# A change to a kernel

A Trainium2 kernel in Tile. Each change is traced through the code before it is run; then its result is given, and at the end why.

## The inputs

From the reference program:

~~~python
D_MODEL = 1024
BATCH = 1
SEQ = 256
DEPTH = 2
HEAD_DIM = 64
A_HEADS = 6
A_KV_HEADS = 2
B_HEADS = 6
C_HEADS = 4
C_KV_HEADS = 2
MIX_WIDTH = HEAD_DIM * (A_HEADS + B_HEADS + C_HEADS)
PROJ_WIDTHS = (A_HEADS * HEAD_DIM, A_KV_HEADS * HEAD_DIM, A_KV_HEADS * HEAD_DIM,
               B_HEADS * HEAD_DIM, B_HEADS * HEAD_DIM, B_HEADS * HEAD_DIM,
               C_HEADS * HEAD_DIM, C_KV_HEADS * HEAD_DIM, C_KV_HEADS * HEAD_DIM)
PROJ_WIDTH = sum(PROJ_WIDTHS)
ROPE_THETA = 10000.0
GRID_W = 64
Q_BLOCK = 128
DILATED_PATTERNS = ((128, 1), (512, 4), (2048, 16))
LOCAL_HALF_WINDOW = 128
LOCAL_BLOCK = 128
PEER_HEADS = 8
N_KEYS = 128
N_EXPERTS = N_KEYS * N_KEYS
PEER_TOPK = 16
PEER_DK = 128
PEER_CHUNK = 128
NORM_EPS = 1e-6
NEG_INF = -1e30
ATTN_SCALE = HEAD_DIM ** -0.5
kernel_name = "hybrid_parallel_heads_peer_encoder"
_drawn_inputs = setup_inputs
def setup_inputs(seed: int = 0) -> dict:
    key = jax.random.key(seed)
    ks = jax.random.split(key, 12)
    f32 = jnp.float32
    nrm = lambda k, shape: jax.random.normal(k, shape, dtype=f32)
    return {
        "x": nrm(ks[0], (BATCH, SEQ, D_MODEL)),
        "attn_norm": 1.0 + 0.02 * nrm(ks[1], (DEPTH, D_MODEL)),
        "w_in": nrm(ks[2], (DEPTH, D_MODEL, PROJ_WIDTH)) * D_MODEL ** -0.5,
        "qk_gain": 1.0 + 0.02 * nrm(ks[3], (DEPTH, 3, 2, HEAD_DIM)),
        "sink_logits": 0.5 * nrm(ks[4], (DEPTH, C_HEADS)),
        "out_norm": 1.0 + 0.02 * nrm(ks[5], (DEPTH, MIX_WIDTH)),
        "w_out": nrm(ks[6], (DEPTH, MIX_WIDTH, D_MODEL)) * MIX_WIDTH ** -0.5,
        "ffn_norm": 1.0 + 0.02 * nrm(ks[7], (DEPTH, D_MODEL)),
        "peer_wq": nrm(ks[8], (DEPTH, D_MODEL, PEER_HEADS * PEER_DK)) * D_MODEL ** -0.5,
        "peer_keys": nrm(ks[9], (DEPTH, PEER_HEADS, 2, N_KEYS, PEER_DK // 2)) * (PEER_DK // 2) ** -0.5,
        "peer_u": nrm(ks[10], (DEPTH, N_EXPERTS, D_MODEL)) * D_MODEL ** -0.5,
        "peer_v": nrm(ks[11], (DEPTH, N_EXPERTS, D_MODEL)) * PEER_HEADS ** -0.5,
    }
def setup_inputs(seed=0):
    import zlib
    import numpy as np
    out = dict(_drawn_inputs(seed))
    spreads = {}
    factors = {'sink_logits': 8.0}
    for name, (base, spread) in spreads.items():
        noise = np.random.default_rng([zlib.crc32(name.encode()), seed]).standard_normal(out[name].shape)
        drawn = base * np.exp(spread * noise) if base else spread * noise
        out[name] = __import__('jax').numpy.asarray(drawn.astype(out[name].dtype))
    for name, factor in factors.items():
        out[name] = (out[name] * factor).astype(out[name].dtype)
    return out
~~~

## The kernel

This version passes the check below. Parts that the changes do not touch are left out, as marked.

~~~python
import math
from contextlib import ExitStack
import concourse.bass as bass
import concourse.tile as tile
from concourse import mybir
from concourse._compat import with_exitstack
F32 = mybir.dt.float32
I32 = mybir.dt.int32
BF = mybir.dt.bfloat16
U32 = mybir.dt.uint32
AF = mybir.ActivationFunctionType
OP = mybir.AluOpType
# ... lines 13 to 22 stand in the diff
C_ID = 0
C_IO = 128
C_BB = 144
C_BC = 656
C_TAB = 1168
C_END = 1680
class Meter:
    def __init__(self, engine, base, column):
        self.engine, self.base, self.column, self.spent = engine, base, column, 0.0
    def __getattr__(self, name):
        f = getattr(self.engine, name)
        def issue(*args, **kw):
            n = 0
            for a in (*args, *kw.values()):
                shape = getattr(a, "shape", None)
                if shape is not None:
                    n = max(n, math.prod(shape[1:]))
            self.spent += self.base + self.column * n
            return f(*args, **kw)
# ... lines 42 to 50 stand in the diff
    cp = ctx.enter_context(tc.tile_pool(name="cp", bufs=1))
# ... lines 52 to 58 stand in the diff
    def slab(name):
        return wp.tile([128, 2048], F32, tag="w8", name=name)
    def bank(tag, name):
        return pa.tile([128, 512], F32, tag=tag, name=name)
# ... lines 63 to 85 stand in the diff
        for i in tiles:
            t = slab(f"{name}{l}_{i}")
            for z in range(parts):
                cs = slice(z * (2048 // parts), (z + 1) * (2048 // parts))
                nc.sync.dma_start(t[:, cs], src[l, i, :, cs])
            dst.setdefault(l, []).append(t)
    def w_kv(l, k, c0, n):
        if n == 256:
            return WKV[l][2].rearrange("p (k c) -> p k c", k=8)[:, k, :]
        i = (0 if c0 == 0 else 3) + k // 4
        return WKV[l][i].rearrange("p (k c) -> p k c", k=4)[:, k % 4, :]
    def w_qi(l, k, c):
        return WQI[l][2 * c + k // 4].rearrange("p (k c) -> p k c", k=4)[:, k % 4, :]
    def w_o(l, m, z):
# ... lines 100 to 126 stand in the diff
        h = sp.tile([128, n], F32, tag="rs_h", name=f"{name}_h")
        r = sp.tile([128, n], F32, tag=tag, name=f"{name}_r")
        dve.tensor_scalar(t, a.bitcast(I32), 1, None, OP.logical_shift_right)
        dve.tensor_scalar(h, a, -0.5, None, OP.mult)
        dve.tensor_scalar(t, t, -1.0, float(0x5F3759DF), OP.mult, OP.add)
        src = t.bitcast(F32)
        for _ in range(3):
            if n == 1:
                dve.scalar_tensor_tensor(out=w, in0=src, scalar=h[:, 0:1], in1=src, op0=OP.mult, op1=OP.mult)
            else:
                dve.tensor_tensor(out=w, in0=src, in1=src, op=OP.mult)
                dve.tensor_tensor(out=w, in0=w, in1=h, op=OP.mult)
            dve.scalar_tensor_tensor(out=r, in0=w, scalar=1.5, in1=src, op0=OP.add, op1=OP.mult)
            src = r
        return r
    def rms_of(src, name, tag="rs_r"):
        sq = big(f"{name}_sq")
        ss = sp.tile([128, 2], F32, tag="ss", name=f"{name}_ss")
# ... lines 145 to 159 stand in the diff
    def norm_h(l, b):
        h = big(f"hT{l}{b}")
        HT[l, b] = h.rearrange("p (k t) -> p k t", k=8)
        def ev(j0, m, p):
# ... lines 164 to 172 stand in the diff
        t2 = big(f"{name}_t2")
        a1 = t1[:, :nh * 64].rearrange("p (h d) -> p h d", d=64)
# ... lines 175 to 192 stand in the diff
                for z in range(2):
# ... lines 194 to 202 stand in the diff
    def proj_kv(l, b, pieces=KCH):
        if (l, b) not in KRAW:
# ... lines 205 to 255 stand in the diff
        if p < 6:
            return 1, [(2 * (p - 3) + s, 2 + 2 * (p - 3) + s) for s in range(2)]
        return 2, [(p - 6 + 2 * s, 8 + s) for s in range(2)]
    KTILE = [0, 0, 0, 1, 2, 3, 4, 4]
    H2, H2T = {}, {}
    GROUPS = ((0, 3), (3, 6), (6, 8))
# ... lines 262 to 272 stand in the diff
                pr = 2 * g + i
                for s in range(2):
                    pe.matmul(SC[g][s][:, i * 256:(i + 1) * 256], QT[s * 64:(s + 1) * 64, pr, :],
                                     KT[s * 64:(s + 1) * 64, KTILE[pr], :], start=True, stop=True)
        def softmax(g):
            P = PR[g] = big(f"P{l}{b}{g}").rearrange("p (j k) -> p j k", j=4)
            m = sp.tile([128, 4], F32, tag="am", name=f"m{l}{b}{g}")
            nm = sp.tile([128, 4], F32, tag="anm", name=f"nm{l}{b}{g}")
            ls = sp.tile([128, 4], F32, tag="als", name=f"l{l}{b}{g}")
            src = {}
            for i in range(2):
                kind, _ = pair_info(2 * g + i)
                for s in range(2):
                    j = 2 * i + s
                    sv = SC[g][s][:, i * 256:(i + 1) * 256]
# ... lines 288 to 298 left out
            dve.tensor_scalar(nm, m, -1.0, None, OP.mult)
            for j in range(4):
                nc.scalar.activation(P[:, j, :], src[j], AF.Exp, bias=nm[:, j:j + 1], scale=1.0,
                                     accum_out=ls[:, j:j + 1])
            es = None
            if g == 3:
                es = sp.tile([128, 4], F32, tag="aes", name=f"es{l}{b}")
                dve.tensor_tensor(out=es, in0=SK, in1=nm, op=OP.add)
                nc.scalar.activation(es, es, AF.Exp)
            SM[g] = ls, es
        def divide(g):
            P = PR[g]
            ls, es = SM[g]
# ... lines 312 to 326 stand in the diff
            hds = []
            for i in range(2):
                kind, hd = pair_info(2 * g + i)
                hds += [(h % 2, 3 * kind + h // 2, vh, 2 * i + s) for s, (h, vh) in enumerate(hd)]
            lo = [a for a in hds if a[0] == 0]
            hi = [a for a in hds if a[0] == 1]
            for pair in zip(lo, hi):
                for t in range(2):
                    for o, mt, vh, j in pair:
# ... lines 336 to 342 stand in the diff
                if a >= e:
                    continue
                src = mix[a // 4][:, a % 4:a % 4 + e - a, :]
                dve.tensor_tensor(out=mT[:, a:e, :], in0=src,
# ... lines 347 to 445 stand in the diff
        EF[l, b] = sp.tile([128, 128], F32, tag="ef", name=f"ef{l}{b}", bufs=1)
        GATE[l, b] = sp.tile([128, 8, 16], F32, tag="gate", name=f"gate{l}{b}")
# ... lines 448 to 487 stand in the diff
        pos = sp.tile([128, 2, 16], U32, tag="rpos", name=f"rpos{nm}")[:, :n]
        FX = {}
        for hh in range(n):
            yield from top16(*[(val[:, p, hh, :], idx[:, p, hh, :], sS[:, p, hh * 128:(hh + 1) * 128], scr[:, p, :])
                               for p in range(2)])
            FX[hh] = sp.tile([128, 2, 16, 16], BF, tag="fx", name=f"fx{nm}{hh}")
            for p in range(2):
                nc.scalar.activation(FX[hh][:, p], idx[:, p, hh, :].unsqueeze(2).to_broadcast([128, 16, 16]),
                                     AF.Copy, scale=128.0 if p == 0 else 1.0)
            c = sp.tile([128, 112], F32, tag="rc", name=f"rc{nm}{hh}")
            dve.tensor_tensor(out=c[:, :64].rearrange("p (a b) -> p a b", a=4),
                                    in0=val[:, 0, hh, 0:4].unsqueeze(2).to_broadcast([128, 4, 16]),
                                    in1=val[:, 1, hh, :].unsqueeze(1).to_broadcast([128, 4, 16]), op=OP.add)
# ... lines 501 to 507 stand in the diff
        aw = sp.tile([128, 2, 16], F32, tag="aw", name=f"aw{nm}")[:, :n]
        ab = sp.tile([128, 2, 2, 16], BF, tag="ab", name=f"ab{nm}")[:, :, :n]
# ... lines 510 to 551 stand in the diff
        t = ROW[l, b, s] = slab(f"uv{l}{b}{s}")
        nc.gpsimd.indirect_dma_start(out=t, out_offset=None, in_=uv_rows[l],
                                     in_offset=bass.IndirectOffsetOnAxis(ap=EI[l, b, s // 16][:, s % 16:s % 16 + 1], axis=0))
    def dots(l, b, s):
        t = ROW[l, b, s]
        nc.vector.scalar_tensor_tensor(out=t[:, :1024], in0=t[:, :1024], scalar=1.0, in1=H2[l, b], op0=OP.mult,
# ... lines 558 to 576 stand in the diff
            dve.tensor_tensor(out=xs, in0=xs, in1=ACC[l, b][z], op=OP.add)
            if l == L - 1:
                nc.sync.dma_start(out[b * 128:(b + 1) * 128, z * 512:(z + 1) * 512], xs)
# ... lines 580 to 607 stand in the diff
    nc.sync.dma_start(GA, gains[0])
# ... lines 609 to 697 stand in the diff
    p = np.arange(128)
    con = np.zeros((128, C_END), np.float32)
# ... lines 700 to 704 left out
    tab = np.zeros((128, 2, 4, 64), np.float32)
# ... lines 706 to 731 left out
def kernel(x, attn_norm, w_in, qk_gain, sink_logits, out_norm, w_out, ffn_norm, peer_wq, peer_keys,
# ... lines 733 to 736 left out
    A = [np.asarray(t) for t in (x, attn_norm, w_in, qk_gain, sink_logits, out_norm, w_out, ffn_norm,
                                 peer_wq, peer_keys, peer_u, peer_v)]
    x, attn_norm, w_in, qk_gain, sink_logits, out_norm, w_out, ffn_norm, peer_wq, peer_keys, peer_u, peer_v = A
    L = w_in.shape[0]
# ... lines 741 to 748 left out
    wkv = np.concatenate([ka, kb, kc, va, vb, vc], axis=2)
    wkv = np.concatenate([slabs(wkv[:, :, :512], 512, 4), slabs(wkv[:, :, 512:768], 256, 8),
                          slabs(wkv[:, :, 768:], 512, 4)], axis=1)
    wqi = slabs(np.concatenate([heads(qa, [0, 3, 1, 4, 2, 5]), qb, heads(qc, [0, 2, 1, 3])], axis=2), 512, 4)
    uv = [np.concatenate([peer_u[l], peer_v[l]], axis=1) for l in range(2)]
    keys = peer_keys.transpose(0, 2, 4, 1, 3).reshape(L, 128, 8, 128)
    gains = np.concatenate([attn_norm.reshape(L, 8, 128).transpose(0, 2, 1),
                            out_norm.reshape(L, 8, 128).transpose(0, 2, 1),
                            ffn_norm.reshape(L, 8, 128).transpose(0, 2, 1)], axis=2)
    e = np.arange(64)
    swA, sw1 = e ^ 16, e ^ 32
    g = qk_gain.reshape(L, 6, 64)
    gs = np.concatenate([g[:, 0:2][:, :, swA], g[:, 2:][:, :, sw1]], axis=1)
    qkg = np.concatenate([g, gs], axis=1).reshape(L, 768)
# ... lines 763 to 769 stand in the diff
    for name, a in arrays.items():
        a = np.ascontiguousarray(a)
        feeds[f"in_{name}_dram"] = a
        args.append(nc.dram_tensor(f"in_{name}_dram", a.shape, mybir.dt.from_np(a.dtype), kind="ExternalInput").ap())
    args.append(nc.dram_tensor("out_0_dram", (256, 1024), F32, kind="ExternalOutput").ap())
# ... lines 775 to 778 left out
~~~

## The check

Each version is built for the chip and then run in the instruction-level simulator with its race detector on. The run must end, and the outputs must be finite and agree with the reference within bounds. A version can fail by a data race, a semaphore race, a deadlock, NaN or inf, wrong values, a read of memory that it has not written, or a refusal by the build. The simulator fills memory that was never written with NaN and refuses most reads of bytes that still belong to an earlier tile. Tile gives a tile its slot at its first write; tiles of one tag take their slots in the order in which the code first writes them, while other ready work may be reordered; a deadlock over slots is found when the kernel is built.

## Change 1, to the kernel above

~~~diff
--- before.py
+++ after.py
@@ -13,10 +13,11 @@
 AX = mybir.AxisListType
 PSUM = bass.MemoryType.PSUM
 NEG = -3.0e38
-N8 = 15
+N8 = 16
+N4 = 10
+NPS = 6
 DVE_SHARE = 1.15
-PE_SHARE = 0.72
-N4 = 9
+PE_SHARE = 0.70
 EPS = 1e-6
 NKV = 1280
 NK = 640
@@ -42,9 +43,9 @@
         return issue
 @with_exitstack
 def tile_trunk(ctx: ExitStack, tc: tile.TileContext, x, wkv, wq_in, w_out, wq, keys, uv0, uv1,
-               cons, qkg, sinks, gains, ffn_gain, out):
+               cons, qkg, sinks, gains, out):
     nc = tc.nc
-    dve = Meter(nc.vector, 0.09, 1 / 960)
+    dve = Meter(nc.vector, 0.15, 1 / 960)
     pe = Meter(nc.tensor, 0.0, 4 / 2400)
     L = wkv.shape[0]
     ctx.enter_context(tc.manual_schedule())
@@ -52,7 +53,7 @@
     wp = ctx.enter_context(tc.tile_pool(name="wp", bufs=N8))
     t4 = ctx.enter_context(tc.tile_pool(name="t4", bufs=N4))
     sp = ctx.enter_context(tc.tile_pool(name="sp", bufs=2))
-    pp = ctx.enter_context(tc.tile_pool(name="pp", bufs=4, space=PSUM))
+    pp = ctx.enter_context(tc.tile_pool(name="pp", bufs=NPS, space=PSUM))
     pa = ctx.enter_context(tc.tile_pool(name="pa", bufs=1, space=PSUM))
     def big(name):
         return t4.tile([128, 1024], F32, tag="t4", name=name)
@@ -63,23 +64,20 @@
     def ps(name):
         return pp.tile([128, 512], F32, tag="ps", name=name)
     X = cp.tile([128, 2, 1024], F32, name="X")
-    CON = cp.tile([128, C_END - C_BB], F32, name="CON")
+    CON = cp.tile([128, C_TAB - C_BB], F32, name="CON")
     CI = cp.tile([128, C_BB], F32, name="CI")
     ident = CI[:, C_ID:C_ID + 128]
     iota = CI[:, C_IO:C_IO + 16]
     biasB = CON[:, 0:512].rearrange("p (b k) -> p b k", b=2)
     biasC = CON[:, 512:1024].rearrange("p (b k) -> p b k", b=2)
-    tab = CON[:, 1024:1536].rearrange("p (b t d) -> p b t d", b=2, t=4)
     iox = cp.tile([128, 16, 16], BF, name="iox")
     ones = cp.tile([128, 1], F32, name="ones")
     dve.memset(ones, 1.0)
     KT = cp.tile([128, 5, 256], F32, name="KT")
     V = cp.tile([128, 2, NK], F32, name="V")
     KEYS = cp.tile([128, 8, 128], F32, name="KEYS")
-    FG = cp.tile([128, 1024], F32, name="FG")
     GA = cp.tile([128, 24], F32, name="GA")
     SK = cp.tile([128, 4], F32, name="SK")
-    RT = cp.tile([128, 2, 2, 6, 64], F32, name="RT")
     QT = cp.tile([128, 8, 128], F32, name="QT")
     WKV, WQI, WO, WQ = {}, {}, {}, {}
     def load(src, dst, l, name, tiles, parts=1):
@@ -100,27 +98,37 @@
         return WO[l][m // 2].rearrange("p (m c) -> p m c", m=2)[:, m % 2, z * 512:(z + 1) * 512]
     def w_q(l, k, h):
         return WQ[l][h // 2].rearrange("p (k c) -> p k c", k=8)[:, k, (h % 2) * 128:(h % 2) * 128 + 128]
-    QG = {}
+    QG, TAB, RT = {}, {}, {}
     def load_small(l):
         if l:
             nc.sync.dma_start(GA, gains[l])
         g = QG[l] = big(f"qkg{l}")
         nc.sync.dma_start(g[:, :768], qkg[l].partition_broadcast(128))
+        t = big(f"tab{l}")
+        nc.sync.dma_start(t[:, :512], cons[:, C_TAB:])
+        TAB[l] = t[:, :512].rearrange("p (b t d) -> p b t d", b=2, t=4)
     def load_late(l):
         nc.sync.dma_start(KEYS, keys[l])
         nc.sync.dma_start(SK, sinks[l].partition_broadcast(128))
-        nc.sync.dma_start(FG, ffn_gain[l].partition_broadcast(128))
     def rope_tables(l):
         gv = QG[l][:, :768].rearrange("p (w s d) -> p w s d", w=2, s=6)
         for b in range(2):
+            t = big(f"rt{l}{b}")
+            r = RT[l, b] = t[:, :768].rearrange("p (w s d) -> p w s d", w=2, s=6)
             for m in range(3):
                 for w in range(2):
                     t = 2 * (m > 0) + w
                     dve.tensor_tensor(
-                        out=RT[:, b, w, 2 * m:2 * m + 2, :], in0=gv[:, w, 2 * m:2 * m + 2, :],
-                        in1=tab[:, b, t:t + 1, :].to_broadcast([128, 2, 64]), op=OP.mult)
-                    dve.tensor_scalar(RT[:, b, w, 2 * m, :], RT[:, b, w, 2 * m, :],
-                                            0.125, None, OP.mult)
+                        out=r[:, w, 2 * m:2 * m + 2, :], in0=gv[:, w, 2 * m:2 * m + 2, :],
+                        in1=TAB[l][:, b, t:t + 1, :].to_broadcast([128, 2, 64]), op=OP.mult)
+                    dve.tensor_scalar(r[:, w, 2 * m, :], r[:, w, 2 * m, :], 0.125, None, OP.mult)
+    room = [NPS]
+    def take(n):
+        while room[0] < n:
+            yield 1
+        room[0] -= n
+    def give(n):
+        room[0] += n
     def rsqrt(a, n, name, tag="rs_r"):
         t = sp.tile([128, n], I32, tag="rs_i", name=f"{name}_i")
         w = sp.tile([128, n], F32, tag="rs_w", name=f"{name}_w")
@@ -145,15 +153,19 @@
         for z in range(2):
             nc.scalar.activation(sq[:, z * 512:(z + 1) * 512], src[:, z * 512:(z + 1) * 512], AF.Square,
                                  scale=1.0 / 32, accum_out=ss[:, z:z + 1])
+        yield 1
         dve.tensor_scalar(ss[:, 0:1], ss[:, 0:1], ss[:, 1:2], EPS, OP.add, OP.add)
         return rsqrt(ss[:, 0:1], 1, name, tag)
     def transposes(src, n, dst_evac, name):
         for j0 in range(0, n, 4):
             m = min(4, n - j0)
+            yield from take(1)
             p = ps(f"{name}_{j0}")
             for j in range(m):
                 pe.transpose(p[:, j * 128:(j + 1) * 128],
                                     src[:, (j0 + j) * 128:(j0 + j + 1) * 128], ident)
+            yield 2
+            give(1)
             dst_evac(j0, m, p[:, :m * 128].rearrange("p (j t) -> p j t", t=128))
     HT = {}
     RH = {}
@@ -164,9 +176,10 @@
             dve.tensor_tensor(out=HT[l, b][:, j0:j0 + m, :], in0=p,
                                     in1=GA[:, j0:j0 + m].unsqueeze(2).to_broadcast([128, m, 128]),
                                     op=OP.mult)
-        transposes(X[:, b, :], 8, ev, f"hTp{l}{b}")
-        RH[l, b] = rms_of(X[:, b, :], f"h{l}{b}", f"rh{b}")
-    def qk_rope(raw, h0, nh, groups, b, name):
+        yield from transposes(X[:, b, :], 8, ev, f"hTp{l}{b}")
+        RH[l, b] = yield from rms_of(X[:, b, :], f"h{l}{b}", f"rh{b}")
+        yield 0
+    def qk_rope(raw, h0, nh, groups, rt, name):
         cs = slice(h0 * 64, (h0 + nh) * 64)
         rawv = raw[:, cs].rearrange("p (h d) -> p h d", d=64)
         t1 = big(f"{name}_t1")
@@ -175,18 +188,18 @@
         a2 = t2[:, :nh * 64].rearrange("p (h d) -> p h d", d=64)
         nc.scalar.activation(t1[:, :nh * 64], raw[:, cs], AF.Square, scale=0.125)
         ss = sp.tile([128, nh], F32, tag="qss", name=f"{name}_ss")
-        yield
+        yield 1
         dve.tensor_reduce(out=ss, in_=a1, axis=AX.X, op=OP.add)
         dve.tensor_scalar(ss, ss, EPS, None, OP.add)
-        yield
+        yield 0
         r = rsqrt(ss, nh, f"{name}_r")
-        yield
+        yield 0
         dve.tensor_tensor(out=rawv, in0=rawv, in1=r.unsqueeze(2).to_broadcast([128, nh, 64]),
                                 op=OP.mult)
-        yield
+        yield 0
         for f, n, s in groups:
             dve.tensor_tensor(out=a1[:, f:f + n, :], in0=rawv[:, f:f + n, :],
-                                    in1=RT[:, b, 0, s:s + 1, :].to_broadcast([128, n, 64]), op=OP.mult)
+                                    in1=rt[:, 0, s:s + 1, :].to_broadcast([128, n, 64]), op=OP.mult)
             q = 2 if s < 2 else 1
             e = 32 // q
             for c in range(q):
@@ -194,9 +207,9 @@
                     o = c * 32 + z * e
                     i = c * 32 + (1 - z) * e
                     dve.tensor_tensor(out=a2[:, f:f + n, o:o + e], in0=rawv[:, f:f + n, i:i + e],
-                                            in1=RT[:, b, 1, s:s + 1, o:o + e].to_broadcast([128, n, e]),
+                                            in1=rt[:, 1, s:s + 1, o:o + e].to_broadcast([128, n, e]),
                                             op=OP.mult)
-            yield
+            yield 0
         dve.tensor_tensor(out=rawv, in0=a1, in1=a2, op=OP.add)
     KRAW = {}
     KCH = ((0, 512), (512, 256), (768, 512))
@@ -205,51 +218,59 @@
             KRAW[l, b] = big(f"kraw{l}{b}")
         raw = KRAW[l, b]
         for c0, n in pieces:
+            yield from take(1)
             p = ps(f"pkv{l}{b}{c0}")
             for k in range(8):
                 pe.matmul(p[:, :n], HT[l, b][:, k, :], w_kv(l, k, c0, n), start=(k == 0), stop=(k == 7))
                 if k % 2 == 1:
-                    yield
+                    yield int(k == 7)
             r = RH[l, b][:, 0:1]
+            give(1)
             if c0 == 0:
                 nc.scalar.activation(raw[:, :512], p, AF.Copy, scale=r)
-                yield
-                yield from qk_rope(raw, 0, 8, ((0, 2, 1), (2, 6, 3)), b, f"kr{l}{b}")
+                yield from qk_rope(raw, 0, 8, ((0, 2, 1), (2, 6, 3)), RT[l, b], f"kr{l}{b}")
             elif c0 == 512:
                 nc.scalar.activation(raw[:, 512:640], p[:, :128], AF.Copy, scale=r)
                 nc.scalar.activation(V[:, b, :128], p[:, 128:256], AF.Copy, scale=r)
-                yield
-                yield from qk_rope(raw, 8, 2, ((0, 2, 5),), b, f"ks{l}{b}")
+                yield from qk_rope(raw, 8, 2, ((0, 2, 5),), RT[l, b], f"ks{l}{b}")
             else:
                 nc.scalar.activation(V[:, b, 128:], p, AF.Copy, scale=r)
-            yield
+            yield 0
     def keys_t(l, b, j0, j1):
+        yield from take(1)
         p = ps(f"kT{l}{b}{j0}")[:, :(j1 - j0) * 128]
         for j in range(j0, j1):
             pe.transpose(p[:, (j - j0) * 128:(j - j0 + 1) * 128],
                                 KRAW[l, b][:, j * 128:(j + 1) * 128], ident)
+        yield 1
+        give(1)
         nc.scalar.activation(KT[:, j0:j1, b * 128:(b + 1) * 128], p.rearrange("p (j t) -> p j t", t=128), AF.Copy)
     QRAW = {}
     def proj_q(l, b):
         raw = QRAW[l, b] = big(f"qraw{l}{b}")
         for c in range(2):
+            yield from take(1)
             p = ps(f"pq{l}{b}{c}")
             for k in range(8):
                 pe.matmul(p, HT[l, b][:, k, :], w_qi(l, k, c),
                                  start=(k == 0), stop=(k == 7))
-                if k == 7:
-                    nc.scalar.activation(raw[:, c * 512:(c + 1) * 512], p, AF.Copy, scale=RH[l, b][:, 0:1])
-                yield
+                yield int(k == 7)
+            give(1)
+            nc.scalar.activation(raw[:, c * 512:(c + 1) * 512], p, AF.Copy, scale=RH[l, b][:, 0:1])
     def rope_q(l, b):
         raw = QRAW[l, b]
-        yield from qk_rope(raw, 0, 16, ((0, 6, 0), (6, 6, 2), (12, 4, 4)), b, f"qr{l}{b}")
-        yield
+        yield from qk_rope(raw, 0, 16, ((0, 6, 0), (6, 6, 2), (12, 4, 4)), RT[l, b], f"qr{l}{b}")
+        yield 0
     def queries_t(l, b):
         raw = QRAW[l, b]
-        def ev(j0, m, p):
-            nc.scalar.activation(QT[:, j0:j0 + m, :], p, AF.Copy)
-        transposes(raw, 8, ev, f"qT{l}{b}")
-        yield
+        for j0 in (0, 4):
+            yield from take(1)
+            p = ps(f"qT{l}{b}{j0}")
+            for j in range(4):
+                pe.transpose(p[:, j * 128:(j + 1) * 128], raw[:, (j0 + j) * 128:(j0 + j + 1) * 128], ident)
+            yield 1
+            give(1)
+            nc.scalar.activation(QT[:, j0:j0 + 4, :], p.rearrange("p (j t) -> p j t", t=128), AF.Copy)
     def pair_info(p):
         if p < 3:
             return 0, [(p + 3 * s, s) for s in range(2)]
@@ -262,11 +283,14 @@
     RF = {}
     def attn(l, b, filler=None):
         idle = filler is not None
+        if not idle:
+            yield from take(2)
         mix = [(bank(f"acc{z}", f"mix{l}{b}{z}") if idle else ps(f"mix{l}{b}{z}")).rearrange("p (m q) -> p m q", m=4)
                for z in range(2)]
         mT = big(f"mT{l}{b}").rearrange("p (m q) -> p m q", m=8)
         sq = big(f"msq{l}{b}").rearrange("p (m q) -> p m q", m=8)
-        SC, PR, PTT, SM = {}, {}, {}, {}
+        SC, PR, PTT, SM, RAW, RM = {}, {}, {}, {}, {}, {}
+        put = set()
         def scores(g):
             SC[g] = [ps(f"sc{l}{b}{g}{s}") for s in range(2)]
             for i in range(2):
@@ -312,15 +336,21 @@
             if es is not None:
                 dve.tensor_tensor(out=ls, in0=ls, in1=es, op=OP.add)
             dve.reciprocal(ls, ls)
-            dve.tensor_tensor(out=P, in0=P, in1=ls.unsqueeze(2).to_broadcast([128, 4, 256]),
-                                    op=OP.mult)
+            if idle:
+                dve.tensor_tensor(out=P, in0=P, in1=ls.unsqueeze(2).to_broadcast([128, 4, 256]), op=OP.mult)
+            else:
+                for j in range(4):
+                    nc.scalar.activation(P[:, j, :], P[:, j, :], AF.Copy, scale=ls[:, j:j + 1])
         def values(g):
             P = PR[g]
             PT = big(f"PT{l}{b}{g}").rearrange("p (t j q) -> p t j q", t=2, j=4)
             for t in range(2):
+                yield from take(1)
                 p = ps(f"pt{l}{b}{g}{t}")
                 for j in range(4):
                     pe.transpose(p[:, j * 128:(j + 1) * 128], P[:, j, t * 128:(t + 1) * 128], ident)
+                yield 1
+                give(1)
                 nc.scalar.activation(PT[:, t, :, :], p.rearrange("p (j q) -> p j q", j=4), AF.Copy)
             PTT[g] = PT
         def pv(g):
@@ -336,7 +366,6 @@
                         pe.matmul(mix[mt // 4][o * 64:o * 64 + 64, mt % 4, :], V[:, t, vh * 64:(vh + 1) * 64],
                                          PTT[g][:, t, j, :], start=(t == 0), stop=(t == 1),
                                          skip_group_check=True)
-        RM = {}
         def leave(g):
             m0, m1 = GROUPS[g]
             for a, e in ((m0, min(m1, 4)), (max(m0, 4), m1)):
@@ -347,99 +376,118 @@
                                         in1=GA[:, 8 + a:8 + e].unsqueeze(2).to_broadcast([128, e - a, 128]),
                                         op=OP.mult)
                 nc.scalar.activation(sq[:, a:e, :], src, AF.Square)
+        def norm_sum(g):
+            m0, m1 = GROUPS[g]
+            yield from take(1)
+            t = ps(f"mss{l}{b}{g}")
+            for m in range(m0, m1):
+                pe.matmul(t[:, 0:1], sq[:, m, :], ones, start=(m == m0), stop=(m == m1 - 1))
+            yield 2
+            give(1)
+            ss = sp.tile([128, 1], F32, tag="mss", name=f"mssb{l}{b}{g}")
+            dve.tensor_scalar(ss, t[:, 0:1], 1.0 / (128 * (m1 - m0)), EPS, OP.mult, OP.add)
+            RM[g] = rsqrt(ss, 1, f"mr{l}{b}{g}")
+            yield 0
+        def add(g, z, p):
+            xs = X[:, b, z * 512:(z + 1) * 512]
+            dve.scalar_tensor_tensor(out=xs, in0=p, scalar=RM[g][:, 0:1], in1=xs, op0=OP.mult, op1=OP.add)
+        def product(g, z):
+            m0, m1 = GROUPS[g]
+            p = ps(f"wo{l}{b}{g}{z}")
+            for m in range(m0, m1):
+                pe.matmul(p, mT[:, m, :], w_o(l, m, z), start=(m == m0), stop=(m == m1 - 1))
+            return p
         def project(g):
-            m0, m1 = GROUPS[g]
-            if idle and g == 0:
-                pw = pa.tile([128, 1024], F32, tag="hm", name=f"wo{l}{b}{g}")
-                pz = [pw[:, 0:512], pw[:, 512:1024]]
-            else:
-                pz = [ps(f"wo{l}{b}{g}{z}") for z in range(2)]
-            def norm():
-                t = ps(f"mss{l}{b}{g}")
-                for m in range(m0, m1):
-                    pe.matmul(t[:, 0:1], sq[:, m, :], ones, start=(m == m0), stop=(m == m1 - 1))
-                ss = sp.tile([128, 1], F32, tag="mss", name=f"mssb{l}{b}{g}")
-                dve.tensor_scalar(ss, t[:, 0:1], 1.0 / (128 * (m1 - m0)), EPS, OP.mult, OP.add)
-                return rsqrt(ss, 1, f"mr{l}{b}{g}")
-            if g == 2:
-                r = norm()
+            yield from norm_sum(g)
             for z in range(2):
-                for m in range(m0, m1):
-                    pe.matmul(pz[z], mT[:, m, :], w_o(l, m, z),
-                                     start=(m == m0), stop=(m == m1 - 1))
-                if g < 2 and z == 0:
-                    r = norm()
-                yield
+                yield from take(1)
+                p = product(g, z)
+                yield 2
+                give(1)
+                add(g, z, p)
+                yield 0
+        def front(g):
+            while g > 1 and g - 2 not in put:
+                yield 1
+            yield from take(2)
+            scores(g)
+            yield 2
+            give(2)
+            softmax(g)
+            yield 2
+            divide(g)
+            yield 1
+            yield from values(g)
+        def back():
+            for g in range(4):
+                while g not in PTT:
+                    yield 1
+                pv(g)
+                put.add(g)
+                yield 2
+                if g:
+                    leave(g - 1)
+                    if g == 3:
+                        give(2)
+                    yield 1
+                    yield from project(g - 1)
+        def chain_idle():
+            scores(0)
+            softmax(0)
+            scores(1)
+            softmax(1)
+            divide(0)
+            steps(filler, 4)
+            rest(keys_t(l, 1, 4, 5))
+            rest(values(0))
+            scores(2)
+            divide(1)
+            softmax(2)
+            pv(0)
+            rest(values(1))
+            scores(3)
+            divide(2)
+            softmax(3)
+            pv(1)
+            rest(values(2))
+            leave(0)
+            divide(3)
+            p0 = [product(0, z) for z in range(2)]
+            rest(norm_sum(0))
             for z in range(2):
-                xs = X[:, b, z * 512:(z + 1) * 512]
-                dve.scalar_tensor_tensor(out=xs, in0=pz[z], scalar=r[:, 0:1], in1=xs,
-                                               op0=OP.mult, op1=OP.add)
-        def wait(n):
-            if idle:
-                steps(filler, n)
-        scores(0)
-        yield
-        softmax(0)
-        yield
-        scores(1)
-        yield
-        softmax(1)
-        yield
-        divide(0)
-        wait(4)
-        yield
+                add(0, z, p0[z])
+            pv(2)
+            rest(values(3))
+            leave(1)
+            p1 = [product(1, 0)]
+            rest(norm_sum(1))
+            pv(3)
+            leave(2)
+            p1.append(product(1, 1))
+            for z in range(2):
+                add(1, z, p1[z])
+            rest(norm_sum(2))
+            for z in range(2):
+                add(2, z, product(2, z))
         if idle:
-            keys_t(l, 1, 4, 5)
-        values(0)
-        scores(2)
-        yield
-        divide(1)
-        softmax(2)
-        yield
-        pv(0)
-        values(1)
-        scores(3)
-        yield
-        divide(2)
-        softmax(3)
-        yield
-        pv(1)
-        values(2)
-        yield
-        leave(0)
-        divide(3)
-        yield
-        yield from project(0)
-        pv(2)
-        values(3)
-        yield
-        leave(1)
-        yield
-        p1 = project(1)
-        next(p1)
-        yield
-        pv(3)
-        yield
-        leave(2)
-        yield
-        yield from p1
-        yield from project(2)
+            chain_idle()
+        else:
+            yield from side_by_side(*[front(g) for g in range(4)], back())
         h2t = big(f"h2T{l}{b}").rearrange("p (k t) -> p k t", k=8)
         H2T[l, b] = h2t
         def ev(j0, m, p):
             dve.tensor_tensor(out=h2t[:, j0:j0 + m, :], in0=p,
                                     in1=GA[:, 16 + j0:16 + j0 + m].unsqueeze(2).to_broadcast([128, m, 128]),
                                     op=OP.mult)
-        transposes(X[:, b, :], 8, ev, f"h2Tp{l}{b}")
-        yield
-        RF[l, b] = rms_of(X[:, b, :], f"f{l}{b}", f"rf{b}")
-        yield
+        yield from transposes(X[:, b, :], 8, ev, f"h2Tp{l}{b}")
+        RF[l, b] = yield from rms_of(X[:, b, :], f"f{l}{b}", f"rf{b}")
+        yield 0
     def mixer_in(l, b):
-        H2[l, b] = pa.tile([128, 1024], F32, tag="hm", name=f"h2p{l}{b}")
-        for z in range(2):
-            hs = slice(z * 512, (z + 1) * 512)
-            dve.scalar_tensor_tensor(out=H2[l, b][:, hs], in0=X[:, b, hs], scalar=RF[l, b][:, 0:1],
-                                           in1=FG[:, hs], op0=OP.mult, op1=OP.mult)
+        h2 = H2[l, b] = big(f"h2{l}{b}")
+        def ev(j0, m, p):
+            nc.scalar.activation(h2[:, j0 * 128:(j0 + m) * 128].rearrange("p (j t) -> p j t", t=128), p, AF.Copy,
+                                 scale=RF[l, b][:, 0:1])
+        yield from transposes(H2T[l, b].rearrange("p k t -> p (k t)"), 8, ev, f"h2p{l}{b}")
     BEST, EF, EI, DOT, DONE, GATE, ACT = {}, {}, {}, {}, {}, {}, {}
     def route_alloc(l, b):
         BEST[l, b] = sp.tile([128, 8, 16], F32, tag="best", name=f"best{l}{b}")
@@ -448,40 +496,44 @@
     def top16(*lists):
         for val, idx, src, scr in lists:
             dve.max(out=val[:, 0:8], in_=src)
-        yield
+        yield 0
         for val, idx, src, scr in lists:
             dve.match_replace(out=scr, in_to_replace=val[:, 0:8], in_values=src, imm_value=NEG)
-        yield
+        yield 0
         for val, idx, src, scr in lists:
             dve.max(out=val[:, 8:16], in_=scr)
-        yield
+        yield 0
         for val, idx, src, scr in lists:
             dve.max_index(out=idx[:, 0:8], in_max=val[:, 0:8], in_values=src)
-        yield
+        yield 0
         for val, idx, src, scr in lists:
             dve.max_index(out=idx[:, 8:16], in_max=val[:, 8:16], in_values=scr)
-        yield
+        yield 0
     def route(l, b, h0, n):
         nm = f"{l}{b}{h0}"
+        yield from take(1)
         pq = ps(f"rq{nm}")
         for hh in range(n):
             h = h0 + hh
             for k in range(8):
                 pe.matmul(pq[:, hh * 128:(hh + 1) * 128], w_q(l, k, h),
                                  H2T[l, b][:, k, :], start=(k == 0), stop=(k == 7))
-            yield
+            yield int(hh == n - 1)
         q2 = sp.tile([128, 256], F32, tag="q2", name=f"q2{nm}", bufs=1)
+        give(1)
         nc.scalar.activation(q2[:, :n * 128], pq[:, :n * 128], AF.Copy)
-        yield
+        yield from take(2)
         sS = sp.tile([128, 2, 256], F32, tag="sS", name=f"sS{nm}", bufs=1)
         pk = [ps(f"rs{nm}{p}") for p in range(2)]
         for hh in range(n):
             for p in range(2):
                 pe.matmul(pk[p][:, hh * 128:(hh + 1) * 128], q2[p * 64:(p + 1) * 64, hh * 128:(hh + 1) * 128],
                                  KEYS[p * 64:(p + 1) * 64, h0 + hh, :], start=True, stop=True)
+        yield 1
+        give(2)
         for p in range(2):
             nc.scalar.activation(sS[:, p, :n * 128], pk[p][:, :n * 128], AF.Copy, scale=RF[l, b][:, 0:1])
-        yield
+        yield 1
         val = sp.tile([128, 2, 2, 16], F32, tag="rval", name=f"rv{nm}")[:, :, :n]
         idx = sp.tile([128, 2, 2, 16], U32, tag="ridx", name=f"ri{nm}")[:, :, :n]
         scr = sp.tile([128, 2, 128], F32, tag="rscr", name=f"rscr{nm}", bufs=1)
@@ -501,7 +553,7 @@
             dve.tensor_tensor(out=c[:, 64:].rearrange("p (a b) -> p a b", a=12),
                                     in0=val[:, 0, hh, 4:16].unsqueeze(2).to_broadcast([128, 12, 4]),
                                     in1=val[:, 1, hh, 0:4].unsqueeze(1).to_broadcast([128, 12, 4]), op=OP.add)
-            yield
+            yield 0
             yield from top16((BEST[l, b][:, h0 + hh, :], pos[:, hh, :], c, scr[:, 0, :112]))
         ia = sp.tile([128, 2, 16], I32, tag="ia", name=f"ia{nm}")[:, :n]
         ib = sp.tile([128, 2, 16], I32, tag="ib", name=f"ib{nm}")[:, :n]
@@ -510,42 +562,42 @@
         dve.tensor_scalar(ia, pos.bitcast(I32), 4, None, OP.logical_shift_right)
         dve.tensor_scalar(ib, pos, 48.0, -48.0, OP.max, OP.add)
         dve.tensor_scalar(ib, ib, 2, None, OP.logical_shift_right)
-        yield
+        yield 0
         dve.tensor_tensor(out=aw, in0=ia, in1=ib, op=OP.max)
         dve.tensor_copy(ab[:, 0], aw)
         t1 = sp.tile([128, 2, 16], F32, tag="rt1", name=f"rt1{nm}")[:, :n]
         dve.tensor_scalar(t1, aw, 4.0, 48.0, OP.mult, OP.add)
         dve.scalar_tensor_tensor(out=t1, in0=aw, scalar=16.0, in1=t1, op0=OP.mult, op1=OP.min)
         dve.tensor_tensor(out=ab[:, 1], in0=pos, in1=t1, op=OP.subtract)
-        yield
+        yield 0
         cs = slice(16 * h0, 16 * (h0 + n))
         for hh in range(n):
             eq = sp.tile([128, 2, 16, 16], BF, tag="eq", name=f"eq{nm}{hh}", bufs=1)
             dve.tensor_tensor(out=eq, in0=ab[:, :, hh, :].unsqueeze(2).to_broadcast([128, 2, 16, 16]),
                                     in1=iox.unsqueeze(1).to_broadcast([128, 2, 16, 16]), op=OP.is_equal)
-            yield
+            yield 0
             dve.tensor_tensor(out=eq, in0=eq, in1=FX[hh], op=OP.mult)
-            yield
+            yield 0
             dve.tensor_reduce(out=EF[l, b][:, 16 * (h0 + hh):16 * (h0 + hh) + 16],
                                     in_=eq.rearrange("p w x k -> p k (w x)"), axis=AX.X, op=OP.add)
-            yield
+            yield 0
         ei = sp.tile([128, 32], I32, tag="ei", name=f"ei{nm}", bufs=6)
         dve.tensor_copy(ei[:, :16 * n], EF[l, b][:, cs])
         for hh in range(n):
             EI[l, b, h0 + hh] = ei[:, 16 * hh:16 * hh + 16]
         DONE.setdefault((l, b), set()).update(range(h0, h0 + n))
-        yield
+        yield 0
         g = GATE[l, b][:, h0:h0 + n, :]
         best = BEST[l, b][:, h0:h0 + n, :]
         s = sp.tile([128, 2], F32, tag="gs", name=f"gs{nm}")[:, :n]
         dve.tensor_tensor(out=g, in0=best, in1=best[:, :, 0:1].to_broadcast([128, n, 16]), op=OP.subtract)
         nc.scalar.activation(g, g, AF.Exp)
-        yield
+        yield 1
         dve.tensor_reduce(out=s, in_=g, axis=AX.X, op=OP.add)
         dve.reciprocal(s, s)
         dve.tensor_tensor(out=g, in0=g, in1=s.unsqueeze(2).to_broadcast([128, n, 16]), op=OP.mult)
         GATED.setdefault((l, b), set()).update(range(h0, h0 + n))
-        yield
+        yield 0
     GATED = {}
     ROW, ACC = {}, {}
     def fetch(l, b, s):
@@ -558,19 +610,15 @@
                                        op1=OP.mult, accum_out=DOT[l, b][:, s:s + 1])
     DG = {}
     def weigh(l, b, s):
-        a = ACT[l, b]
-        nc.scalar.activation(a[:, s:s + 2], DOT[l, b][:, s:s + 2], AF.Gelu)
-        gate = GATE[l, b].rearrange("p h k -> p (h k)")
-        for i in range(s, s + 2):
-            nc.scalar.activation(a[:, i:i + 1], a[:, i:i + 1], AF.Copy, scale=gate[:, i:i + 1])
-        for i in range(s, s + 2):
-            d = DG[l, b, i] = sp.tile([128, 128], F32, tag="dg", name=f"dg{l}{b}{i}", bufs=6)
-            nc.scalar.activation(d, ident, AF.Copy, scale=a[:, i:i + 1])
+        a = ACT[l, b][:, s:s + 1]
+        nc.scalar.activation(a, DOT[l, b][:, s:s + 1], AF.Gelu)
+        nc.scalar.activation(a, a, AF.Copy, scale=GATE[l, b].rearrange("p h k -> p (h k)")[:, s:s + 1])
+        d = DG[l, b, s] = sp.tile([128, 128], F32, tag="dg", name=f"dg{l}{b}{s}", bufs=4)
+        nc.scalar.activation(d, ident, AF.Copy, scale=a)
     def gather_up(l, b, s):
-        for i in range(s, s + 2):
-            for h in range(2):
-                nc.tensor.matmul(ACC[l, b][h], DG[l, b, i], ROW[l, b, i][:, 1024 + h * 512:1536 + h * 512],
-                                 start=(i == 0), stop=(i == 127), skip_group_check=True)
+        for h in range(2):
+            nc.tensor.matmul(ACC[l, b][h], DG[l, b, s], ROW[l, b, s][:, 1024 + h * 512:1536 + h * 512],
+                             start=(s == 0), stop=(s == 127), skip_group_check=True)
     def settle(l, b):
         for z in range(2):
             xs = X[:, b, z * 512:(z + 1) * 512]
@@ -580,28 +628,51 @@
     def open_block(l, b):
         DOT[l, b] = sp.tile([128, 128], F32, tag="dot", name=f"dot{l}{b}")
         ACT[l, b] = sp.tile([128, 128], F32, tag="act", name=f"act{l}{b}")
-        mixer_in(l, b)
     uv_rows = (uv0, uv1)
-    def run(*gens):
-        gens = list(gens)
-        while gens:
-            for g in list(gens):
-                if next(g, 0) == 0:
-                    gens.remove(g)
     def chain(*gens):
         for g in gens:
-            for _ in g:
-                yield 1
+            yield from g
     def once(f, *a):
         f(*a)
-        yield 1
+        yield 0
     def steps(gen, n):
         for _ in range(n):
-            if next(gen, 0) == 0:
+            if next(gen, None) is None:
                 return
     def rest(gen):
         for _ in gen:
             pass
+    def side_by_side(*gens):
+        due = {g: 0 for g in gens}
+        now = 0
+        while due:
+            for g in list(due):
+                while due.get(g, now + 1) <= now:
+                    n = next(g, None)
+                    if n is None:
+                        del due[g]
+                    else:
+                        due[g] = now + n
+                        if n == 0:
+                            yield 0
+            if due and min(due.values()) > now:
+                now += 1
+                yield 1
+    class Lane:
+        def __init__(self, *gens):
+            self.gen, self.due, self.left = chain(*gens), 0, True
+        def step(self, now=None):
+            if not self.left or (now is not None and self.due > now):
+                return False
+            n = next(self.gen, None)
+            self.left = n is not None
+            if now is not None:
+                self.due = now + (n or 0)
+            return True
+    def finish(*lanes, until=None):
+        while any(x.left for x in lanes) and not (until and until()):
+            for x in lanes:
+                x.step()
     HEADS = ((0, 1), (1, 1), (2, 2), (4, 2), (6, 2))
     nc.sync.dma_start(X[:, 0, :], x[0:128, :])
     nc.sync.dma_start(CI, cons[:, :C_BB])
@@ -609,89 +680,83 @@
     load(wkv, WKV, 0, "wkv", (0, 1), 2)
     nc.sync.dma_start(X[:, 1, :], x[128:256, :])
     load(wkv, WKV, 0, "wkv", (2,))
-    nc.sync.dma_start(CON[:, 1024:], cons[:, C_TAB:])
     load_small(0)
     load(wkv, WKV, 0, "wkv", (3, 4))
     load(wq_in, WQI, 0, "wqi", range(4))
-    nc.sync.dma_start(CON[:, :1024], cons[:, C_BB:C_TAB])
+    nc.sync.dma_start(CON, cons[:, C_BB:C_TAB])
     load_late(0)
     dve.tensor_copy(iox, iota.unsqueeze(2).to_broadcast([128, 16, 16]))
-    norm_h(0, 0)
+    rest(norm_h(0, 0))
     kv = proj_kv(0, 0)
     steps(kv, 4)
-    norm_h(0, 1)
+    rest(norm_h(0, 1))
     rope_tables(0)
     rest(kv)
     rest(proj_q(0, 0))
     rest(rope_q(0, 0))
-    keys_t(0, 0, 0, 4)
-    keys_t(0, 0, 4, 5)
+    rest(keys_t(0, 0, 0, 4))
+    rest(keys_t(0, 0, 4, 5))
     for l in range(L):
         if l:
-            norm_h(l, 1)
+            rest(norm_h(l, 1))
         load(w_out, WO, l, "wo", range(4))
         rest(proj_kv(l, 1, KCH[:2]))
         if l == 0:
             rest(queries_t(0, 0))
-        keys_t(l, 1, 0, 4)
+        rest(keys_t(l, 1, 0, 4))
         values1 = proj_kv(l, 1, KCH[2:])
-        at = attn(l, 0, values1)
-        steps(at, 5)
-        rest(values1)
+        rest(attn(l, 0, values1))
         load(wq, WQ, l, "wq", range(4))
-        rest(at)
         open_block(l, 0)
         route_alloc(l, 0)
+        rq = Lane(*[route(l, 0, *h) for h in HEADS])
+        def routed(h, b):
+            return len(GATED.get((l, b), ())) >= min(h + 1, 8)
+        hm = mixer_in(l, 0)
         pq1 = proj_q(l, 1)
-        rq = chain(*[route(l, 0, *h) for h in HEADS])
-        def routed(h, b):
-            while len(GATED.get((l, b), ())) < min(h + 1, 8):
-                steps(rq, 1)
         while 0 not in DONE.get((l, 0), ()):
-            steps(rq, 1)
+            rq.step()
+            steps(hm, 1)
             steps(pq1, 1)
-        bg = chain(pq1, rope_q(l, 1), queries_t(l, 1), attn(l, 1))
+        rest(hm)
         fetch(l, 0, 0)
         rest(pq1)
-        routed(1, 0)
+        finish(rq, until=lambda: routed(1, 0))
+        bg = Lane(rope_q(l, 1), queries_t(l, 1), attn(l, 1), mixer_in(l, 1))
+        now = 0
         for b in range(2):
             ACC[l, b] = [bank(f"acc{z}", f"acc{l}{b}{z}") for z in range(2)]
             d0, p0 = dve.spent, pe.spent
             for s in range(128):
-                routed(min(s // 16 + 1, 7) if s % 16 else s // 16, b)
+                now += 1
+                while (dve.spent - d0 < DVE_SHARE * (s + 1) and pe.spent - p0 < PE_SHARE * (s + 1)
+                       and (bg.step(now) or rq.step(now))):
+                    pass
+                finish(rq, bg, until=lambda: routed(min(s // 16 + 1, 7) if s % 16 else s // 16, b))
+                if b == 0 and s == 100:
+                    finish(bg, rq)
+                    route_alloc(l, 1)
+                    rq = Lane(*[route(l, 1, *h) for h in HEADS])
+                if b == 0 and s == 114:
+                    finish(rq, until=lambda: routed(0, 1))
+                    open_block(l, 1)
+                if b == 1 and s == 16 and l + 1 < L:
+                    load_small(l + 1)
+                    load(wkv, WKV, l + 1, "wkv", range(5))
+                    rope_tables(l + 1)
+                    bg = Lane(norm_h(l + 1, 0), proj_kv(l + 1, 0), keys_t(l + 1, 0, 0, 4), keys_t(l + 1, 0, 4, 5),
+                              once(load, wq_in, WQI, l + 1, "wqi", range(4)), once(load_late, l + 1),
+                              proj_q(l + 1, 0), rope_q(l + 1, 0), queries_t(l + 1, 0))
+                if b == 1 and s == 72:
+                    finish(rq, bg, until=lambda: not rq.left)
                 if b or s:
                     fetch(l, b, s)
                 dots(l, b, s)
                 if b == 1 and s == 1:
                     settle(l, 0)
-                turn = 0
-                while dve.spent - d0 < DVE_SHARE * (s + 1) and pe.spent - p0 < PE_SHARE * (s + 1):
-                    gens = (rq, bg) if turn % 2 == 0 else (bg, rq)
-                    if next(gens[0], 0) == 0 and next(gens[1], 0) == 0:
-                        break
-                    turn += 1
-                if s % 2:
-                    weigh(l, b, s - 1)
-                    if s > 1:
-                        gather_up(l, b, s - 3)
-                if b == 0 and s == 100:
-                    rest(bg)
-                    rest(rq)
-                    route_alloc(l, 1)
-                    rq = chain(*[route(l, 1, *h) for h in HEADS])
-                if b == 1 and s == 16 and l + 1 < L:
-                    load_small(l + 1)
-                    load(wkv, WKV, l + 1, "wkv", range(5))
-                    rope_tables(l + 1)
-                    bg = chain(once(norm_h, l + 1, 0), proj_kv(l + 1, 0), once(keys_t, l + 1, 0, 0, 4),
-                               once(keys_t, l + 1, 0, 4, 5), once(load, wq_in, WQI, l + 1, "wqi", range(4)),
-                               once(load_late, l + 1), proj_q(l + 1, 0), rope_q(l + 1, 0), queries_t(l + 1, 0))
-                if b == 1 and s == 72:
-                    rest(rq)
-            gather_up(l, b, 126)
-            if b == 0:
-                open_block(l, 1)
-        rest(bg)
+                weigh(l, b, s)
+                gather_up(l, b, s)
+        finish(bg)
         settle(l, 1)
 def _constants():
     import numpy as np
@@ -763,7 +828,7 @@
     arrays = {
         "x": x.reshape(256, 1024), "wkv": wkv, "wqi": wqi, "w_out": slabs(w_out, 1024, 2),
         "wq": slabs(peer_wq, 256, 8), "keys": keys, "uv0": uv[0], "uv1": uv[1], "cons": _constants(), "qkg": qkg, "sinks": sink_logits[:, [0, 2, 1, 3]],
-        "gains": gains, "ffn_gain": ffn_norm,
+        "gains": gains,
     }
     nc = _bacc.Bacc("TRN2", target_bir_lowering=False, num_devices=1, dynamic_dma_scratch_size=4096)
     feeds, args = {}, []
~~~

### Trace

1. Hunks in order.
- Constants: `wp` 15→16 slots, `t4` 9→10, `NPS = 6`.
- `ffn_gain` leaves the signature; the DVE meter base becomes 0.15.
- `pp` 4→6 banks.
- `CON` shrinks; `FG` and `RT` leave `cp`.
- `TAB[l]` and `RT[l, b]` become `t4` tiles; `room`/`take`/`give` count `ps` banks.
- `rms_of`, `transposes`, `norm_h`, `keys_t` become generators; `qk_rope` takes `rt`.
- `proj_kv`, `proj_q`, `queries_t` evacuate after a yield.
- `attn`: ScalarE divide, `front`/`back`, `chain_idle`; `mixer_in` builds `H2` in `t4` by transposes; tag `hm` goes.
- `route`: yields carry delays, `take`/`give`.
- `weigh`/`gather_up`: one row each, `dg` 6→4.
- `Lane`, `finish`, `side_by_side`.
- Main loop: `rest(values1)` removed, `bg` before `rq`, `gather_up(l, b, s)` at step s.
- Feeds lose `ffn_gain`.

2. Space. SBUF per partition grows by 8 KiB (`wp`) + 4 KiB (`t4`) = 12288 B. It loses 2048 (`CON`) + 4096 (`FG`) + 6144 (`RT`) + 1024 (`dg`) = 13312 B. The net is 1024 B less. PSUM is 6 `ps` + `acc0` + `acc1` = 8 banks; the Trainium skill, "PSUM — Partial Sum Buffer", gives 8 banks per partition. Both fit.

3. Tables. `load_small` writes `t[:, :512]` from `cons[:, C_TAB:]`, 1680 − 1168 = 512 columns. In `rope_tables`, `r` is bound before `t` is rebound to an integer. m = 0..2 and w = 0..1 cover all 768 columns. `RT[l, 0]` and `RT[l, 1]` are both written before any `qk_rope` of layer l.

4. `mixer_in`. `H2T` is [feature, k, token] times `GA[:, 16:24]`. Transposing block j gives [token, feature], and `scale=RF[l, b][:, 0:1]` is per token. That equals the old X·r·FG. j0 = 0 and 4 write all 1024 columns. `rest(hm)` precedes `dots(l, 0, 0)`, and `finish(bg, rq)` at s = 100 covers block 1. ScalarE reading PSUM and VectorE reading two SBUF inputs from partition 0 are legal.

5. Do 10 `t4` slots suffice?
- Start: QG, TAB, HT00, HT01, RT00, RT01 = 6; then HT00, HT01, two RT, KRAW, t1, t2 = 7.
- Block 0 loop: H2, H2T, mT, msq and two groups of P and PT = 8, bounded by `while g > 1 and g - 2 not in put`.
- Block 1 after s = 16: H2, H2T, two RT, HT, KRAW, t1, t2 = 8.
- The middle of `softmax` is left out, so any tile taken there is not counted.
`wp` peaks at wkv 5 + wqi 4 + wq 4 = 13, leaving 3 row slots, each freed by `gather_up` of its own step. No cycle arises from the printed lines.

6. Who finishes `values1`? It is `proj_kv(l, 1, KCH[2:])`, the piece c0 = 768.
- `take(1)` finds `room` = 6 (5 in layer 1) and yields nothing.
- The loop yields at k = 1, 3, 5, 7 with values 0, 0, 0, 1.
- `give(1)` and `nc.scalar.activation(V[:, b, 128:], p, AF.Copy, scale=r)` stand after the fourth yield.
- `chain_idle` calls `steps(filler, 4)`: four `next` calls, the last stopping at `yield int(k == 7)`.
- The old code ran `rest(values1)` after `steps(at, 5)`. That line is removed, `rest(attn(l, 0, values1))` drains only `attn`, and `filler` appears nowhere else.
So the copy into `V[:, 1, 128:640]` is never issued, in either layer.

7. Who reads those bytes? The other writers of `V` are `V[:, b, :128]` at c0 = 512 and `V[:, 0, 128:]` from the fully drained block-0 generator. `pv` reads `V[:, t, vh * 64:(vh + 1) * 64]` for t = 0, 1.
- `pv(0)`: pairs 0 and 1, vh = 0, 1, columns 0:128, written.
- `pv(1)`: pair 3 gives vh = 2, 3, columns 128:256 at t = 1, unwritten.
- `pv(2)`: vh = 4..7; `pv(3)`: vh = 8, 9, up to column 640, unwritten too.
`V` is a `cp` tile with its own slot and no earlier owner, so these bytes hold the NaN fill. The t = 1 matmul adds NaN into `mix`. `leave(1)` carries it to `mT` and `sq`, and `add(1, z, ...)` puts it in `X[:, 0, :]` in layer 0. This holds on every schedule.

8. The lost `give(1)` leaves `room` at 5 in layer 0 and 4 in layer 1. Can a `take` spin for ever while tracing? With 4, `mix` holds 2 and a `front` needs 2. The other holders (`values`, `project`, `route`) give back after one or two ticks without a further `take`; `route` gives 1 before it takes 2. At `rest(hm)`, `rq` holds at most 2 and `pq1` 1, leaving 1. Tracing ends.

9. `acc0`/`acc1` have one slot each. `gather_up(l, 1, 0)` is now issued at s = 0, before `settle(l, 0)` at s = 1, which releases the slots. Is there a cycle? TensorE waits for `settle`. Ahead of `settle` on VectorE stand `dots(l, 1, 1)`, which needs only a free row slot, and the `rq` steps of that tick. A matmul issued in that tick is followed by `yield 1`, so no VectorE work of the tick depends on it. The untimed `finish(..., routed(1, 1))` could add such work, but routes (0,1) and (1,1) cost about 9 DVE units each against 28 × 1.15 = 32 units over s = 100..127, so it has nothing to do. No cycle follows from the stated slot rules; what `manual_schedule` adds is not printed.

10. `KEYS` is overwritten by `load_late(l + 1)` in `bg`, which now has priority. Does `route(l, 1, 6, 2)` read it later? `bg` first needs about 20 PE units at 0.70 per step, so s ≈ 28. `rq` runs alone from s = 100 to s = 15 of block 1: at least 32 + 18 = 50 DVE units, against about 49 for the first four routes. The last key matmuls then fall near or before s = 16. The margin is estimated, and a miss would give only wrong values later. `GA` is reloaded at s = 16, after its last layer-l reader at s ≤ 100 of block 0.

11. `gather_up`: `start=(s == 0)`, `stop=(s == 127)`, one group per bank; `dg` is written and read within a step. The ScalarE divide uses `ls[:, j:j + 1]` after `reciprocal`, a tracked dependency.

12. Weighing. The missing evacuation of steps 6 and 7 is certain and is met in `pv(1)` of layer 0, block 0. A build deadlock on `acc` is possible only through unseen builder behaviour, and the `KEYS` order comes later. The forecast is NaN on the way and in the output; a report of the same access as an unwritten read is the next most likely form.

Verdict before the run: it produces NaN or inf (chance of passing: 3 in 100).

### Result

The version read memory that it had not written, or went out of bounds.

~~~text
RuntimeError: Attempt to read data for sbuf tensor V_82 (id: 12) accessed memory that's uninitialized
~~~

## Trying a fix

Steps 6 and 7 found it: tensor `V_82` is `V`, whose block-1 columns 128:640 lack the copy held behind the fourth yield of `values1`. A repair must exhaust `filler` before `pv(1)`; doing so in `chain_idle` also restores the lost `give(1)`.

~~~diff
--- before.py
+++ after.py
@@ -438,5 +438,5 @@
             softmax(1)
             divide(0)
-            steps(filler, 4)
+            rest(filler)
             rest(keys_t(l, 1, 4, 5))
             rest(values(0))
~~~

`rest(filler)` makes the same four matmul steps and then issues the copy into `V[:, 1, 128:]`, ahead of every `pv`, and `room` returns to 6. No tile or bank is added. What remains are the risks that the first fault hid: `gather_up(l, 1, 0)` before `settle(l, 0)` on the `acc` slots, the ten `t4` slots, and the estimated margin by which the last key matmuls precede `load_late(l + 1)`. They seem likely to hold. Chance of passing: 77 in 100.

The patched version passed the check.

The pass confirms that draining `filler` in `chain_idle` cures the fault; the patched version was not run on a chip. The drain stands before `keys_t(l, 1, 4, 5)`, where the starting kernel also had it, so it gives up no part of the change. The three risks named in the forecast did not show in this run, which does not give the size of the margin for `KEYS`.

## Why change 1 failed

The deciding rule comes from the message: a matmul's read of an SBUF operand that nothing wrote stops the run at the read. In the starting kernel the `pv` reads were protected by `rest(values1)` after `steps(at, 5)`. By the code, a chip would be harmed too (not run): the matmuls would multiply stale bytes as the values of keys 128 to 255 for 8 of the 10 value heads.

The trace in hindsight. The cause was reached; the form of failure was missed. Step 6 decided it, and step 7 located the read, but "adds NaN into `mix`" and "puts it in `X[:, 0, :]`" are false: the run stops at the read of `V`, before any NaN travels. Step 12's "NaN on the way and in the output" falls with it; its second choice, an unwritten read, was the result. The second fault, the lost `give(1)` of step 8, is absent from the patched version. Step 5 rested on left-out `softmax` lines and step 9 on unseen `manual_schedule` behaviour; the build succeeded, which settles both deadlock doubts. Steps 9 and 10 also miscount the loop: block 1's `rq` is made after the `while` of s = 100, so it is stepped there from s = 101, in 27 steps of the loop (a share of about 31 units), and `bg` is replaced after the `while` of s = 16, so `rq` has the loop alone for 17 steps of block 1 (a share of about 19.5). The sum of these shares stays near 50. Step 10 rested on estimated units; the patched version passed with the change's shares kept, so the order of `KEYS` held there, with a margin that remains an estimate.

To carry over. When code is cut into generators stepped a fixed number of times, count the yields against the `next` calls and find the call that drains each generator past its last write. A matmul operand in SBUF that nothing wrote was stopped here at the read as uninitialized, before any NaN could spread.
